# A change to a kernel

A Trainium2 kernel in Tile. Each change is traced through the code before it is run; then its result is given, and at the end why.

## The inputs

From the reference program:

~~~python
D_MODEL = 1024
BATCH = 1
SEQ = 2048
DEPTH = 1
GRID_W = 64
CTX_LEN = 256
EPS = 1e-6
N_MOD = 6
D_MIX = D_MODEL
D_GROUP = D_MIX // 4
HY_WIDTH = D_GROUP
HY_ORDER = 2
HY_SHORT = 3
HY_FREQS = 16
HY_EMB = 1 + 2 * HY_FREQS
HY_FFN = 64
HY_SIN_FREQ = 1.0
HY_DECAY_MIN = 3.07
HY_DECAY_MAX = 15.35
S5_WIDTH = D_GROUP
S5_H = 16
S5_G = S5_WIDTH // S5_H
S5_P = 64
S5_DT_MIN = 0.001
S5_DT_MAX = 0.1
POOL_WIDTH = D_GROUP
POOL_WINDOWS = (2, 4, 8, 16)
POOL_GC = POOL_WIDTH // len(POOL_WINDOWS)
ATT_HEAD_DIM = 64
ATT_Q_HEADS = D_GROUP // ATT_HEAD_DIM
ATT_KV_HEADS = 2
ATT_Q_PER_KV = ATT_Q_HEADS // ATT_KV_HEADS
ATT_SCALE = 1.0 / math.sqrt(ATT_HEAD_DIM)
ROPE_AXIS_DIM = ATT_HEAD_DIM // 2
ROPE_THETA = 10000.0
Q_BLOCK = 128
D_FF = 4 * D_MODEL
IN_COLS = 3 * HY_WIDTH + S5_WIDTH + POOL_WIDTH + ATT_Q_HEADS * ATT_HEAD_DIM + 2 * ATT_KV_HEADS * ATT_HEAD_DIM
kernel_name = "hybrid_parallel_heads_diffusion_block"
~~~

The reference program's inputs, by name, type and shape:

~~~text
x: float32 [1, 2048, 1024]
c: float32 [1, 1024]
ctx: float32 [1, 256, 1024]
c_ctx: float32 [1024]
mod_w: float32 [1, 1024, 6144]
mod_b: float32 [1, 6144]
norm_pre_mix: float32 [1, 1024]
norm_post_mix: float32 [1, 1024]
norm_pre_mlp: float32 [1, 1024]
norm_post_mlp: float32 [1, 1024]
w_in: float32 [1, 1024, 1792]
w_out: float32 [1, 1024, 1024]
hy_conv_w: float32 [1, 3, 768]
hy_conv_b: float32 [1, 768]
hy_ffn_w1: float32 [1, 33, 64]
hy_ffn_b1: float32 [1, 64]
hy_ffn_w2: float32 [1, 64, 64]
hy_ffn_b2: float32 [1, 64]
hy_ffn_w3: float32 [1, 64, 1024]
hy_decay: float32 [1, 2, 2, 256]
hy_bias: float32 [1, 2, 256]
s5_a_re: float32 [1, 2, 16, 64]
s5_a_im: float32 [1, 2, 16, 64]
s5_log_dt: float32 [1, 2, 16]
s5_b_re: float32 [1, 2, 16, 64, 16]
s5_b_im: float32 [1, 2, 16, 64, 16]
s5_c_re: float32 [1, 2, 16, 16, 64]
s5_c_im: float32 [1, 2, 16, 16, 64]
s5_d: float32 [1, 256]
s5_glu_w: float32 [1, 256, 256]
s5_glu_b: float32 [1, 256]
pool_w: float32 [1, 4, 64, 64]
pool_scale: float32 [1, 256]
att_q_norm: float32 [1, 64]
att_k_norm: float32 [1, 64]
mlp_w1: float32 [1, 1024, 4096]
mlp_w2: float32 [1, 4096, 1024]
~~~

## The kernel

This version passes the check below. Parts that the changes do not touch are left out, as marked.

~~~python
import math
from contextlib import ExitStack
import numpy as np
import concourse.bass as bass
import concourse.tile as tile
from concourse import mybir
F32 = mybir.dt.float32
F32R = mybir.dt.float32r
AF = mybir.ActivationFunctionType
ALU = mybir.AluOpType
AX = mybir.AxisListType
L = 2048
LC = 256
LT = L + LC
D = 1024
KD = D // 128
DFF = 4096
EPS = 1e-6
MAGIC = 12582912.0
TWO_PI = (6.28125, 2029.0 / 2 ** 20, 2 * math.pi - 6.28125 - 2029.0 / 2 ** 20)
HPI = 3.1415925
TURN = 6.283185
# ... lines 23 to 81 left out
def load(nc, pool, src, name, eng=None):
    t = pool.tile(list(src.shape), F32, name=name)
    (eng or nc.sync).dma_start(t, src)
    return t
def hyena_filters(nc, tc, psum, a, k_d):
    with tc.tile_pool(name="hf", reuse_waits="tile", bufs=1) as P:
# ... lines 88 to 91 left out
        h2 = P.tile([128, 32, 128], F32, name="hh2")
        nc.gpsimd.memset(h2, 0.0)
        w3 = P.tile([128, 512], F32, name="hw3")
        dec = P.tile([128, 512], F32, name="hdec")
        with tc.tile_pool(name="hff", reuse_waits="tile", bufs=2) as F:
            feats = F.tile([66, 2048], F32, name="feats", bufs=1)
# ... lines 98 to 104 left out
            h1 = F.tile([128, 2048], F32, name="hh1", bufs=1)
            for i in range(4):
                cols = slice(512 * i, 512 * i + 512)
                for layer in range(2):
                    u = F.tile([128, 512], F32, name="hu")
                    ps = psum.tile([128, 512], F32, tag=("pa", "ps")[layer], name="ps", bufs=2)
# ... lines 111 to 118 left out
                    k = F.tile([128, 512], F32, name="hk")
# ... lines 120 to 125 left out
        with tc.tile_pool(name="hf2", reuse_waits="tile", bufs=2) as P2:
            mz = P2.tile([128, 32, 128], F32, name="mzk", bufs=1)
            for i in range(4):
                nc.sync.dma_start(mz[:, 8 * i:8 * i + 8], a["hy_MZ"][:, 8 * i:8 * i + 8])
            def time_domain(i, tk):
                o, h = divmod(i, 2)
                cs = slice(256 * o + 128 * h, 256 * o + 128 * h + 128)
                for j in range(8):
                    ps = psum.tile([128, 4, 128], F32, tag="pa", name="ps", bufs=2)
                    e = P2.tile([128, 4, 128], F32, name="hexp")
# ... lines 136 to 144 left out
            def spectrum(i, tk):
                o, h = divmod(i, 2)
                yk = P2.tile([128, 32, 128], F32, name="yk", bufs=1)
                tags = ("ps", "pa") if i == 3 else ("ps", "ps")
                for j in range(8):
                    ps = psum.tile([128, 16, 32], F32, tag=tags[j % 2], name="ps", bufs=2)
# ... lines 151 to 153 left out
                for j in range(8):
                    qs = slice(4 * j, 4 * j + 4)
                    ps = psum.tile([128, 4, 128], F32, tag=tags[j % 2], name="ps", bufs=2)
# ... lines 157 to 162 left out
            for i in range(5):
                tk = P2.tile([128, 128, 32], F32, name="tk") if i < 4 else None
# ... lines 165 to 172 left out
def hyena_conv(nc, tc, psum, a, C, k_d, zn, gates, finish):
    with tc.tile_pool(name="hc", reuse_waits="tile", bufs=1) as P, tc.tile_pool(name="hc2", reuse_waits="tile", bufs=2) as P2, \
            tc.tile_pool(name="hc3", reuse_waits="tile", bufs=2) as P3:
# ... lines 176 to 178 left out
        sgn = P.tile([128, 1], F32, name="sgn")
        nc.gpsimd.memset(sgn[lo], -1.0)
        nc.gpsimd.memset(sgn[hi], 1.0)
        for o in range(2):
            zq = P2.tile([64, 256, 32], F32, tag="big", name="zq")
            for cb in range(2):
                for j in range(8):
                    ps = psum.tile([64, 4, 128], F32, tag="ps", name="ps")
                    for k in range(4):
                        nc.tensor.transpose(ps[:, k], zn[cb].rearrange("p (t1 t2) -> p t2 t1", t2=32)[:, 4 * j + k], C["id"])
                    nc.scalar.activation(zq[:, 128 * cb:128 * cb + 128, 4 * j:4 * j + 4], ps.rearrange("p t c -> p c t"), AF.Copy)
                    yield 1.0
            s2 = P2.tile([128, 32, 256], F32, tag="big", name="s2")
            for j in range(16):
                ps = psum.tile([128, 16, 32], F32, tag="ps", name="ps")
# ... lines 194 to 197 left out
            v = P2.tile([128, 32, 256], F32, tag="big", name="v")
            def product(j):
                qs = slice(2 * j, 2 * j + 2)
                mz = P3.tile([128, 2, 128], F32, name="mz")
                nc.sync.dma_start(mz, a["hy_MZ"][:, qs])
                gg = P3.tile([128, 2, 128], F32, name="gg", bufs=3)
                nc.sync.dma_start(gg, a["hy_G"][:, qs])
                kk = P3.tile([128, 2, 2, 256], F32, name="kk")
                for i in range(2):
                    for h in (lo, hi):
                        nc.sync.dma_start(kk[h, i], k_d[o, i, :, qs])
                if j == 0:
                    nc.sync.dma_start(kk[64:65, 0, 0], k_d[o, 1, 0:1, 0])
                    nc.gpsimd.memset(kk[0:1, 1, 0], 0.0)
                    nc.gpsimd.memset(kk[64:65, 1, 0], 0.0)
                zp = psum.tile([128, 2, 256], F32, tag="ps", name="ps")
                for k in range(2):
                    nc.tensor.matmul(zp[:, k], lhsT=mz[:, k], rhs=s2[:, 2 * j + k], start=True, stop=True)
                zs = P3.tile([128, 2, 256], F32, name="zs")
                nc.scalar.activation(zs, zp, AF.Copy)
                w = P3.tile([128, 2, 256], F32, name="w")
                nc.vector.scalar_tensor_tensor(w, zp, sgn, kk[:, 0], op0=ALU.mult, op1=ALU.mult)
                zx = P3.tile([128, 2, 256], F32, name="zx")
                nc.gpsimd.tensor_tensor(zx[hi], zs[lo], kk[lo, 1], ALU.mult)
                nc.gpsimd.tensor_tensor(zx[lo], zs[hi], kk[hi, 1], ALU.mult)
                nc.vector.tensor_tensor(w, w, zx, ALU.add)
                return w, gg
            def back(j, w, gg):
                vp = psum.tile([128, 2, 256], F32, tag="ps", name="ps")
                for k in range(2):
                    nc.tensor.matmul(vp[:, k], lhsT=gg[:, k], rhs=w[:, k], start=True, stop=True)
                nc.scalar.activation(v[:, 2 * j:2 * j + 2], vp, AF.Copy)
            held = None
            for j in range(17):
                nxt = product(j) if j < 16 else None
                if held:
                    back(j - 1, *held)
                held = nxt
                yield 4.4
            vt = P2.tile([128, 32, 256], F32, tag="big", name="vt")
            def turned(j):
                cs = slice(16 * j, 16 * j + 16)
                nc.vector.transpose(vt[:, :, cs].rearrange("p t c -> p c t"), v[:, :, cs].rearrange("p q c -> p c q"))
            def gated(cb, z, j):
                zo = z.rearrange("p (t1 t2) -> p t2 t1", t2=32)
                ps = psum.tile([128, 8, 64], F32, tag="ps", name="ps")
                for k in range(8):
                    nc.tensor.matmul(ps[:, k], lhsT=vt[:, 8 * j + k, 128 * cb:128 * cb + 128], rhs=bm, start=True, stop=True)
                nc.vector.tensor_tensor(zo[:, 8 * j:8 * j + 8], ps, zo[:, 8 * j:8 * j + 8], ALU.mult)
            zn = [gates(o, cb) for cb in range(2)]
            for j in range(20):
                if j < 16:
                    turned(j)
                if 10 <= j < 18 and j % 2:
                    gated(0, zn[0], (j - 11) // 2)
                yield 2.6
                if j >= 18:
                    gated(1, zn[1], 2 * j - 36)
                    yield 2.6
                    gated(1, zn[1], 2 * j - 35)
                    yield 2.6
            if o == 1:
                for cb in range(2):
                    finish(cb, zn[cb])
def hyena_inputs(w1, b1, w2, b2, w3, decay, fbias):
    f = np.float32
# ... lines 264 to 282 left out
def exp_exact(nc, pool, x, out, shape, tag):
    v = nc.vector
    k = pool.tile(shape, F32, tag=tag + "k", name=tag + "k")
    m = pool.tile(shape, F32, tag=tag + "m", name=tag + "m")
    q = pool.tile(shape, F32, tag=tag + "q", name=tag + "q")
# ... lines 288 to 304 left out
def cmul(eng, pool, out, x, y, shape, tag):
    t = pool.tile(shape, F32, tag=tag + "t", name=tag + "t")
    u = pool.tile(shape, F32, tag=tag + "u", name=tag + "u")
    b = lambda v: v.unsqueeze(1).to_broadcast(shape)
    eng.tensor_tensor(t, b(x[:, 0]), y, ALU.mult)
    eng.tensor_tensor(u, b(x[:, 1]), y, ALU.mult)
    eng.tensor_tensor(out[:, 0], t[:, 0], u[:, 1], ALU.subtract)
    eng.tensor_tensor(out[:, 1], t[:, 1], u[:, 0], ALU.add)
def powers(eng, pool, z, n, tag):
    k = 1
    while k < n - 1:
        m = min(k, n - 1 - k)
        sh = [128, 2, 16, m]
        cmul(eng, pool, z[:, :, :, k + 1:k + 1 + m], z[:, :, :, 1:1 + m], z[:, :, :, k:k + 1].to_broadcast(sh), sh, f"{tag}{m}")
        k += m
def unit_modulus(eng, pool, z, shape, tag):
    t = pool.tile(shape, F32, tag=tag + "t", name=tag + "t")
    eng.tensor_tensor(t, z, z, ALU.mult)
    eng.tensor_tensor(t[:, 0], t[:, 0], t[:, 1], ALU.add)
    eng.tensor_scalar(t[:, 0], t[:, 0], -0.5, 1.5, op0=ALU.mult, op1=ALU.add)
    eng.tensor_tensor(z, z, t[:, 0].unsqueeze(1).to_broadcast(shape), ALU.mult)
def s5_inputs(a_re, a_im, log_dt, b_re, b_im, c_re, c_im, d, glu_b):
    f = np.float32
    cols = lambda t: t.transpose(0, 2, 1).reshape(128, 16)
    bt = [t.transpose(0, 2, 1, 3).reshape(128, 16, 16) for t in (b_re, b_im)]
    ct = [t.transpose(0, 3, 1, 2).reshape(128, 16, 16) for t in (c_re, c_im)]
    eye = np.tile(np.eye(16, dtype=f), (8, 1))
    return dict(s5_are=cols(a_re), s5_aim=cols(a_im), s5_ldt=np.repeat(log_dt, 64, axis=0),
                s5_b=np.stack(bt, 1), s5_c=np.stack(ct, 1), s5_d=d.reshape(2, 128).T, s5_eye=eye,
                s5_glub=glu_b.reshape(2, 128).T)
def s5_tables(nc, tc, psum, a, C, la_d, tab_d, g_d):
    V, G = nc.vector, nc.gpsimd
    with tc.tile_pool(name="st", reuse_waits="tile", bufs=1, side="right") as P, \
            tc.tile_pool(name="st2", reuse_waits="tile", bufs=2, side="right") as P2:
        are = load(nc, P, a["s5_are"], "sare")
# ... lines 340 to 346 left out
        T = lambda n, s=S: P.tile(list(s), F32, name=n)
# ... lines 348 to 392 left out
        for _ in range(3):
# ... lines 394 to 429 left out
        GT = P.tile([128, 2, 2, 16, 16], F32, name="sGT")
        tp = [psum.tile([128, 16, 2, 16], F32, tag="st", name="ps", bufs=2) for _ in range(2)]
        for j in range(8):
            gs = slice(2 * j, 2 * j + 2)
            wt = P2.tile([128, 2, 4, 128], F32, name="swt", bufs=1)
            ro = P2.tile([128, 2, 2, 256], F32, name="sro", bufs=1)
            fr, fn, u, v = [P2.tile([128, 2, 17, 16], F32, name=f"sf{i}", bufs=1) for i in range(4)]
# ... lines 437 to 453 left out
            wr, wi = [P2.tile([128, 2, 16, 16], F32, name=f"sw{i}", bufs=1) for i in range(2)]
            u, v = [P2.tile([128, 2, 17, 16], F32, name=f"sf{i}", bufs=1)[:, :, 0:16] for i in (2, 3)]
# ... lines 456 to 462 left out
            for g in range(2):
                ps = psum.tile([128, 4, 128], F32, tag="ss", name="ps", bufs=1)
                for i, w in enumerate((wr, wi)):
                    for q in range(2):
                        nc.tensor.transpose(ps[:, 2 * i + q], w[:, g, 8 * q:8 * q + 8].rearrange("p s h -> p (s h)"), C["id"])
# ... lines 468 to 472 left out
        for gh in range(2):
            ps = psum.tile([128, 2, 2, 128], F32, tag="ss", name="ps", bufs=1)
            for d in range(2):
                for q in range(2):
                    nc.tensor.transpose(ps[:, d, q], GT[:, q, d, 8 * gh:8 * gh + 8].rearrange("p g h -> p (g h)"), C["id"])
            pv = ps.rearrange("p d q (k h) -> p d (q k) h", h=16)
            gt = P.tile([128, 31, 16], F32, name="sgt")
# ... lines 480 to 485 left out
def s5_main(nc, tc, psum, a, C, la_d, tab_d, g_d, U, finish, side):
    V, G = nc.vector, nc.gpsimd
    with tc.tile_pool(name="sm", reuse_waits="tile", bufs=1) as P:
# ... lines 489 to 491 left out
        Y = P.tile([128, 16, 256], F32, name="sY")
        lo, hi = slice(0, 64), slice(64, 128)
        C2, L2 = [128, 2, 160], [128, 2, 128]
        with tc.tile_pool(name="sm1", reuse_waits="tile", bufs=1) as Q, tc.tile_pool(name="sm2", reuse_waits="tile", bufs=2) as P2:
            la, ea, eb = [load(nc, Q, t, f"srt{i}") for i, t in enumerate(la_d)]
            gv = g_d.rearrange("a (g h) n -> h (a g) n", h=16)
            def states(g):
                tb = P2.tile([128, 512], F32, name="stab")
                nc.sync.dma_start(tb, tab_d[:, g, 0:512])
                E = P2.tile(C2, F32, name="sE")
                et = P2.tile([128, 2, 2, 160], F32, name="sEt", bufs=1)
# ... lines 503 to 509 left out
                ps = psum.tile(C2, F32, tag="ps", name="ps")
# ... lines 511 to 514 left out
                t = P2.tile([128, 2, 2, 160], F32, name="sxt")
                for i in range(2):
                    V.tensor_tensor(t[:, i], ps, E[:, i:i + 1].to_broadcast(C2), ALU.mult)
                x = P2.tile(C2, F32, name="sxs")
                G.tensor_tensor(x[:, 0], t[:, 0, 0], t[:, 1, 1], ALU.add)
                G.tensor_tensor(x[:, 1], t[:, 0, 1], t[:, 1, 0], ALU.subtract)
                st = P2.tile(C2, F32, name="sst")
# ... lines 522 to 527 left out
                u = P2.tile([128, 2, 2, 128], F32, name="svt")
                for i in range(2):
                    V.tensor_tensor(u[:, i], st[:, :, lat], E[:, i:i + 1, lat].to_broadcast(L2), ALU.mult)
                vv = P2.tile(L2, F32, name="svv", bufs=4)
# ... lines 532 to 534 left out
            def readout(gp, vvs):
                T = P2.tile([128, 2, 384], F32, name="sT")
                for s in range(8):
                    nc.sync.dma_start(T[16 * s:16 * s + 16], gv[:, 2 * gp:2 * gp + 2, (7 - s) * 16:(31 - s) * 16])
                tb = P2.tile([128, 2, 512], F32, name="stab2")
                nc.sync.dma_start(tb, tab_d[:, 2 * gp:2 * gp + 2, 512:])
                py = psum.tile([128, 2, 256], F32, tag="ps", name="ps")
# ... lines 542 to 561 left out
        with tc.tile_pool(name="sm3", reuse_waits="tile", bufs=1) as Q:
            gT = [Q.tile([128, L], F32, name=f"sgT{i}") for i in range(2)]
            for hb in range(2):
                for q in range(4):
                    ps = psum.tile([128, 4, 128], F32, tag="ps", name="ps")
                    for i in range(4):
                        nc.tensor.transpose(ps[:, i], Y[:, 4 * q + i, 128 * hb:128 * hb + 128], C["id"])
# ... lines 569 to 574 left out
            for hb in range(2):
                for t in range(4):
                    yo = Q.tile([128, 512], F32, name="syo", bufs=2)
                    ts = slice(512 * t, 512 * t + 512)
                    ps = psum.tile([128, 512], F32, tag="ps", name="ps")
# ... lines 580 to 590 left out
def rsqrt(nc, pool, v, y, n, tag):
    V = nc.vector
    t = pool.tile([128, n], F32, tag=tag + "t", name=tag + "t", bufs=3)
    V.tensor_scalar(t.bitcast(I32), v.bitcast(I32), 1, None, op0=ALU.logical_shift_right)
    V.tensor_scalar(y.bitcast(I32), t.bitcast(I32), -1.0, float(0x5F3759DF), op0=ALU.mult, op1=ALU.add)
    for _ in range(3):
        V.tensor_tensor(t, v, y, ALU.mult)
        V.scalar_tensor_tensor(t, t, -0.5, y, op0=ALU.mult, op1=ALU.mult)
        V.scalar_tensor_tensor(y, t, 1.5, y, op0=ALU.add, op1=ALU.mult)
def row_rstd(nc, pool, halves, rs, tag):
    V = nc.vector
    st = pool.tile([128, 2, 6], F32, tag=tag + "s", name=tag + "s", bufs=3)
    mv = pool.tile([128, 2], F32, tag=tag + "m", name=tag + "m", bufs=3)
    for i in range(2):
        V.bn_stats(st[:, i], halves[i])
    V.bn_aggr(mv, st)
    V.scalar_tensor_tensor(mv[:, 0:1], mv[:, 0:1], mv[:, 0:1], mv[:, 1:2], op0=ALU.mult, op1=ALU.add)
    V.tensor_scalar(mv[:, 0:1], mv[:, 0:1], EPS, None, op0=ALU.add)
    rsqrt(nc, pool, mv[:, 0:1], rs, 1, tag)
def split(nc, src, hi, lo, hi_eng, lo_eng):
    if hi_eng is nc.scalar:
        nc.scalar.activation(hi, src, AF.Copy)
    else:
        hi_eng.tensor_copy(hi, src)
    lo_eng.tensor_tensor(lo, src, hi.bitcast(F32), ALU.subtract)
def mm3(nc, out, lh, ll, rh, rl, start, stop, onto=False):
    nc.tensor.matmul(out, lhsT=lh, rhs=rh, start=start, stop=False, skip_group_check=onto)
    nc.tensor.matmul(out, lhsT=lh, rhs=rl, start=False, stop=False, skip_group_check=onto)
    nc.tensor.matmul(out, lhsT=ll, rhs=rh, start=False, stop=stop, skip_group_check=onto)
def mod_first(nc, tc, psum, Q, a, C, ab, sc):
    if True:
        mb = load(nc, Q, a["mod_bc"], "mbc")
        gp = load(nc, Q, a["g_pre"], "gpre")
        for h in range(2):
            row = Q.tile([2, 2, 512], F32, name="mrow")
            for j in range(2):
                ps = psum.tile([2, 512], F32, tag="mp", name="ps", bufs=1)
                c0 = 1024 * h + 512 * j
                for k in range(8):
                    w = Q.tile([128, 512], F32, name="mw", bufs=3)
# ... lines 631 to 635 left out
            pt = psum.tile([128, 8, 2], F32, tag="mp", name="ps", bufs=1)
            for j in range(8):
                nc.tensor.transpose(pt[:, j], row[:, j // 4, 128 * (j % 4):128 * (j % 4) + 128], C["id"][0:2, 0:2])
# ... lines 639 to 642 left out
W_COLS = ((1024, 1280), (1280, 1792), (0, 512), (512, 1024))
def load_w_in(nc, Q, a, g, bufs):
    c0, c1 = W_COLS[g]
    for k in range(8):
        t = Q.tile([128, c1 - c0], F32, name="wst", bufs=bufs)
        nc.sync.dma_start(t, a["w_in"][128 * k:128 * k + 128, c0:c1])
        yield t
def split_w_in(nc, P, g, k, t, w):
    c0, c1 = W_COLS[g]
    h = P.tile([128, c1 - c0], F32R, name=f"wh{g}{k}")
    l = P.tile([128, c1 - c0], F32R, name=f"wl{g}{k}")
    split(nc, t, h, l, nc.scalar, nc.vector if g == 1 and k % 2 else nc.gpsimd)
    w.append((k, c0, c1, h, l))
def norm_block(nc, P, src, bufs):
    x = P.tile([128, D], F32, name="x", tag="x", bufs=bufs)
    for rows, sl in src:
        nc.sync.dma_start(x[sl], rows)
    rs = P.tile([128, 1], F32, name="rs", bufs=4)
    row_rstd(nc, P, [x[:, 0:512], x[:, 512:1024]], rs, "rr")
    nc.scalar.activation(x, x, AF.Copy, scale=rs)
    return x
def project(nc, tc, psum, xs, a, C, w, ab, edges, cT_d, pT_d, uT_d, qk_d, v_d):
    V, G = nc.vector, nc.gpsimd
    col = lambda i: lambda k, c0, c1: next(e[i][:, c0 - e[1]:c1 - e[1]] for e in w if e[0] == k and e[1] <= c0 < e[2])
    wh, wl = col(3), col(4)
    with tc.tile_pool(name="pj", reuse_waits="tile", bufs=1) as P, tc.tile_pool(name="pj2", reuse_waits="tile", bufs=2) as P2:
# ... lines 669 to 671 left out
        def make_hT(xs, s):
            n = 128 * len(xs)
            hT = []
            with tc.high_priority():
                for k in range(8):
                    ps = psum.tile([128, 512], F32, tag="ps", name="ps")
                    for i, x in enumerate(xs):
                        nc.tensor.transpose(ps[:, 128 * i:128 * i + 128], x[:, 128 * k:128 * k + 128], C["id"])
                    h = P2.tile([128, 512], F32, name="h")
                    nc.scalar.activation(h[:, :n], ps[:, :n], AF.Identity, bias=ab[:, s, 1, k:k + 1], scale=ab[:, s, 0, k:k + 1])
                    hh = P2.tile([128, 2, 512], F32R, name="hT", bufs=HT)
# ... lines 683 to 685 left out
        def mm_ct(ps, hT, c0, n):
            for k in range(8):
                mm3(nc, ps, wh(k, c0, c0 + 128), wl(k, c0, c0 + 128), hT[k][:, 0, :n], hT[k][:, 1, :n], k == 0, k == 7)
        def mm_tc(ps, hT, i, c0, c1):
            ts = slice(128 * i, 128 * i + 128)
            for k in range(8):
                mm3(nc, ps, hT[k][:, 0, ts], hT[k][:, 1, ts], wh(k, c0, c1), wl(k, c0, c1), k == 0, k == 7)
        def s_part(hT, nsub, c0, nc_):
            ut = P.tile([64, 16, 8, 16], F32, name="ut", bufs=1)
            per = 128 // nc_
            for i in range(nsub):
                ps = psum.tile([128, 256], F32, tag="ps", name="ps")
                mm_tc(ps, hT, i, 1024, 1280)
                for j in range(per):
                    nc.scalar.activation(ut[0:nc_, :, per * i + j],
                                         ps[nc_ * j:nc_ * j + nc_].rearrange("p (g h) -> p g h", h=16), AF.Copy)
            nc.sync.dma_start(uT_d[c0:c0 + nc_], ut[0:nc_].rearrange("p g s h -> p (g s h)"))
        def qk_post(src, nh, h0, blk, dst):
            sh = [128, nh, 64]
            q = P2.tile(sh, F32, name="q", tag="q")
            sq = P2.tile(sh, F32, name="sq", tag="sq", bufs=1)
            nc.scalar.activation(q, src, AF.Copy)
            G.tensor_tensor(sq, q, q, ALU.mult)
            ms = P2.tile([128, nh], F32, name="ms", tag=f"ms{nh}")
            rs = P2.tile([128, nh], F32, name="qrs", tag=f"qrs{nh}")
# ... lines 711 to 715 left out
            if blk is not None:
# ... lines 717 to 721 left out
                t2 = P2.tile(sh, F32, name="qt", tag="qt", bufs=1)
# ... lines 723 to 729 left out
        def latent_tile(t, hT):
            for i in range(4):
                blk = 4 * t + i
                ps = psum.tile([128, 512], F32, tag="ps", name="ps")
                mm_tc(ps, hT, i, 1280, 1792)
                vv = P2.tile([128, 128], F32, name="vv")
# ... lines 736 to 741 left out
            for b in range(6):
                ps = psum.tile([128, 8, 64], F32, tag="ps", name="ps")
                mm_ct(ps, hT, 128 * b, 512)
                y = P.tile([128, 64, 8], F32, name="y", bufs=2)
# ... lines 746 to 757 left out
            for b in range(2):
                ps = psum.tile([128, 8, 64], F32, tag="ps", name="ps")
                mm_ct(ps, hT, 768 + 128 * b, 512)
                y = P.tile([128, 64, 8], F32, name="y", bufs=2)
                nc.scalar.activation(y.rearrange("p c s -> p s c"), ps, AF.Copy)
                nc.sync.dma_start(pT_d[:, b, 512 * t:512 * t + 512], y.rearrange("p c s -> p (c s)"))
                yield 5
        def ctx_tile(hT):
            s_part(hT, 2, 0, 32)
            for i in range(2):
                blk = 16 + i
                ps = psum.tile([128, 256], F32, tag="ps", name="ps")
                mm_tc(ps, hT, i, 1536, 1792)
                vv = P2.tile([128, 128], F32, name="vv")
                nc.scalar.activation(vv, ps[:, 128:256], AF.Copy)
                nc.sync.dma_start(v_d[:, blk], vv)
                qk_post(ps[:, 0:128].rearrange("p (h d) -> p h d", d=64), 2, 4, None, qk_d[:, blk, 4:6])
        def latent_rows(t):
            xv = a["x"].rearrange("(t c s) d -> t s c d", t=4, s=8)[t]
            return [[(xv[2 * i], slice(0, 64)), (xv[2 * i + 1], slice(64, 128))] for i in range(4)]
# ... lines 778 to 782 left out
NB = LT // 128
HT = 8
PB = 7
P4 = 6
LEAD = 5
def attention(nc, tc, psum, P, a, C, qk_d, v_d, yT_d):
    V, G = nc.vector, nc.gpsimd
    pS = lambda: psum.tile([128, 512], F32, tag="pS", name="pS", bufs=2)
    pT = lambda shape: psum.tile(shape, F32, tag="pT", name="pT", bufs=3)
    flat = lambda t: t.rearrange("p a b -> p (a b)").bitcast(F32)
    def keys(kv):
        KT, VV = [], []
        for c in range(5):
            nb = 4 if c < 4 else 2
            kt = P.tile([128, 512], F32R, name="KT", bufs=7)
            KT.append(kt)
            k = P.tile([128, 4, 64], F32, name="kin", bufs=2)
            nc.sync.dma_start(k[:, :nb], qk_d[:, 4 * c:4 * c + nb, 4 + kv])
            kk = P.tile([128, 4, 2, 64], F32R, name="kk", bufs=1)
            nc.scalar.activation(kk[:, :nb, 0], k[:, :nb], AF.Copy)
            V.tensor_tensor(kk[:, :nb, 1], k[:, :nb], kk[:, :nb, 0].bitcast(F32), ALU.subtract)
            ps = pT([128, 4, 128])
            for i in range(nb):
                nc.tensor.transpose(ps[:, i], flat(kk[:, i]), C["id"])
            nc.scalar.activation(kt[:, :128 * nb], ps[:, :nb].rearrange("p a b -> p (a b)"), AF.Copy)
            v = P.tile([128, 4, 64], F32, name="vin", bufs=1)
            nc.sync.dma_start(v[:, :nb], v_d[:, 4 * c:4 * c + nb, 64 * kv:64 * kv + 64])
            vv = P.tile([128, 4, 2, 64], F32R, name="VV", bufs=6)
            nc.scalar.activation(vv[:, :nb, 0], v[:, :nb], AF.Copy)
            G.tensor_tensor(vv[:, :nb, 1], v[:, :nb], vv[:, :nb, 0].bitcast(F32), ALU.subtract)
            VV += [vv[:, i].rearrange("p a b -> p (a b)") for i in range(nb)]
        return KT, VV
    def head_scores(QT, h, KT, rinv):
        mx = P.tile([128, 6], F32, name="mx", bufs=6)
        sm = P.tile([128, 4], F32, name="sm", bufs=6)
        ch = []
        for j in range(5):
            n = 512 if j < 4 else 256
            s = pS()
            for i in range(2):
                nc.tensor.matmul(s[:, :n], lhsT=QT[:, h, i], rhs=KT[j][:, :n], start=i == 0, stop=i == 1)
            if j == 4:
                ch.append((P.tile([128, 256], F32, name="p4", bufs=P4), 256))
            elif j % 2 == 0:
                ch.append((P.tile([128, 1024], F32, name="p", bufs=PB), 1024))
            p = ch[-1][0]
            c0 = 512 * j - 1024 * (j // 2)
            V.tensor_scalar(p[:, c0:c0 + n], s[:, :n], 1.0, -3.0e38, op0=ALU.mult, op1=ALU.max,
                            accum_out=mx[:, j:j + 1])
            if j < 4:
                yield None
        V.tensor_reduce(mx[:, 5:6], mx[:, 0:5], axis=AX.X, op=ALU.max, negate=True)
        yield [c[0] for c in ch]
        for j, (p, n) in enumerate(ch):
            nc.scalar.activation(p[:, :n], p[:, :n], AF.Exp, bias=mx[:, 5:6], accum_out=sm[:, j:j + 1])
            if j < 2:
                yield None
        V.reduce_sum(sm[:, 3:4], sm[:, 0:3], axis=AX.X)
        V.reciprocal(rinv[:, h:h + 1], sm[:, 3:4])
    def score_stream():
        late = iter(())
        for kv, qb in units:
            if kv not in kvs:
                kvs[kv] = keys(kv)
            KT = kvs[kv][0]
            q = P.tile([128, 2, 64], F32, name="qin", bufs=2)
            nc.sync.dma_start(q, qk_d[:, qb, 2 * kv:2 * kv + 2])
            qq = P.tile([128, 2, 2, 2, 64], F32R, name="qq", bufs=1)
            G.tensor_copy(qq[:, :, 0, 0], q)
            G.tensor_copy(qq[:, :, 0, 1], q)
            for i in range(2):
                G.tensor_tensor(qq[:, :, 1, i], q, qq[:, :, 0, 0].bitcast(F32), ALU.subtract)
            ps = pT([128, 2, 2, 128])
            for h in range(2):
                for i in range(2):
                    nc.tensor.transpose(ps[:, h, i], flat(qq[:, h, i]), C["id"])
            QT = P.tile([128, 2, 2, 128], F32R, name="QT", bufs=2)
            nc.scalar.activation(QT, ps, AF.Copy, scale=0.125)
            rinv = P.tile([128, 2], F32, name="rinv", bufs=4)
            pr = []
            ready.append((pr, rinv))
            for h in range(2):
                g = head_scores(QT, h, KT, rinv)
                for _ in range(5):
                    c = next(g)
                    next(late, None)
                    yield
                pr.append(c)
                late = g
        for _ in late:
            pass
    units = [(kv, qb) for kv in range(2) for qb in range(16)]
    kvs = {0: keys(0)}
    ready = []
# ... lines 877 to 879 left out
    for u, (kv, qb) in enumerate(units):
        VV = kvs[kv][1]
        if u % 2 == 0:
            o2 = psum.tile([128, 2, 256], F32, tag="po", name="po", bufs=1)
        o = o2[:, u % 2]
        for b2 in range(NB // 2):
# ... lines 886 to 888 left out
            pr, rinv = ready[u]
            tp = pT([128, 2, 2, 128])
            for b in range(2):
                c, i = divmod(2 * b2 + b, 8)
                for h in range(2):
                    nc.tensor.transpose(tp[:, b, h], pr[h][c][:, 128 * i:128 * i + 128], C["id"])
            tv = tp.rearrange("p b h q -> p b (h q)")
            if b2 in (4,):
                pf = P.tile([128, 2, 256], F32, name="pf", bufs=1)
                nc.scalar.activation(pf, tv, AF.Copy)
                pt = P.tile([128, 2, 2, 256], F32R, name="ptg", bufs=1)
                split(nc, pf, pt[:, 0], pt[:, 1], V, G)
            else:
                pt = P.tile([128, 2, 2, 256], F32R, name="pt", bufs=3)
                split(nc, tv, pt[:, 0], pt[:, 1], nc.scalar, V)
            for b in range(2):
                kb = 2 * b2 + b
                for i in range(2):
                    nc.tensor.matmul(o, lhsT=VV[kb], rhs=pt[:, i, b], start=kb == 0 and i == 0,
                                     stop=kb == NB - 1 and i == 1)
            yield 1.3
        if u % 2 == 0:
            continue
        r = pT([64, 2, 256])
        for j in range(2):
            for h in range(2):
                nc.tensor.matmul(r[:, j, 128 * h:128 * h + 128], lhsT=ready[u - 1 + j][1][:, h:h + 1].to_broadcast([128, 64]),
                                 rhs=C["id"], is_transpose=True, start=True, stop=True)
        t = P.tile([64, 3, 2, 256], F32, name="olo", bufs=1)
        nc.scalar.activation(t[:, 0], o2[64:128], AF.Copy)
# ... lines 919 to 922 left out
        if i == 1:
            yT = P.tile([64, 2, 512], F32, name="yT", bufs=1)
# ... lines 925 to 932 left out
def pool_mixer(nc, tc, psum, P, a, C, pT_d, finish):
    V, G = nc.vector, nc.gpsimd
# ... lines 935 to 938 left out
    M = 512
    N = M + 16
    for b in range(2):
        for t in range(4):
            u = P.tile([128, N], F32, name="pu")
# ... lines 944 to 950 left out
            w = [P.tile([128, N], F32, name=f"pw{i}") for i in range(2)]
            src, dst = w
            G.tensor_tensor(src[:, 1:], u[:, 0:N - 1], u[:, 1:], ALU.add)
            def dbl(dst, src, r, lo):
                G.tensor_tensor(dst[lo:, 2 * r:N - 2 * r + 1], src[lo:, r:N - 3 * r + 1], src[lo:, 3 * r:N - r + 1], ALU.add)
# ... lines 956 to 968 left out
            y = P.tile([128, M], F32, name="py")
            ps = psum.tile([128, M], F32, tag="ps", name="ps")
# ... lines 971 to 974 left out
def mod_sums(nc, tc, a, sc, acc_d):
    with tc.tile_pool(name="mr", reuse_waits="tile", bufs=1, side="right") as Q:
        for part in range(8):
            acc = Q.tile([128, 512], F32, name="macc", bufs=1)
            c0 = 2048 + 512 * part
            for k in range(8):
                w = Q.tile([128, 512], F32, name="mw2", bufs=3)
# ... lines 982 to 988 left out
def mod_rest(nc, tc, psum, P, a, C, acc_d, rows_d, cols_d):
    V = nc.vector
    ones = P.tile([128, 128], F32, name="ones")
# ... lines 992 to 994 left out
    cols = P.tile([128, 2, 8], F32, name="mcols")
    for part in (3, 4, 2, 5):
        if part in (3, 4):
            pc = psum.tile([128, 8], F32, tag="ps", name="ps")
        for h in range(2):
            hs = slice(512 * h, 512 * h + 512)
            acc = P.tile([128, 512], F32, name="mac2")
            nc.sync.dma_start(acc, acc_d[:, 2 * part + h - 4])
            if part in (2, 5):
                r = int(part == 5)
                gr = P.tile([128, 512], F32, name="gr")
                nc.sync.dma_start(gr, a["g_post"][:, r, hs])
                mbr = P.tile([1, 512], F32, name="mbr")
                nc.sync.dma_start(mbr, a["mod_br"][:, r, hs])
                ps = psum.tile([128, 512], F32, tag="ps", name="ps")
# ... lines 1010 to 1022 left out
def load_w_out(nc, P, Q, a):
    wh = P.tile([128, 8, D], F32R, name="owh")
    wl = P.tile([128, 8, D], F32R, name="owl")
    for k in range(8):
        for h in range(2):
            hs = slice(512 * h, 512 * h + 512)
            w = Q.tile([128, 512], F32, name="ow", bufs=2)
            nc.sync.dma_start(w, a["w_out"][128 * k:128 * k + 128, hs])
            split(nc, w, wh[:, k, hs], wl[:, k, hs], (nc.scalar, nc.gpsimd)[h], nc.gpsimd)
        yield 3
    return wh, wl
def mix_out(nc, P, psum, PI, H, a, C, w, rows_d, cols_d, mT_d, x1_d, h2_d, t_d, raw):
    V, G = nc.vector, nc.gpsimd
# ... lines 1036 to 1038 left out
    def block(blk):
        ts = slice(128 * blk, 128 * blk + 128)
        m = PI.tile([128, 8, 128], F32, name="m", bufs=2)
        nc.sync.dma_start(m, mT_d[:, :, ts])
        mh = PI.tile([128, 2, 8, 128], F32R, name="mh", bufs=2)
        split(nc, m, mh[:, 0], mh[:, 1], nc.scalar, V)
        x = P.tile([128, D], F32, name="xr", bufs=2)
        nc.sync.dma_start(x, a["x"][ts])
        ps = [psum.tile([128, 512], F32, tag="ps", name="ps") for _ in range(2)]
# ... lines 1048 to 1051 left out
        rs = P.tile([128, 1], F32, name="ors", bufs=4)
        row_rstd(nc, P, ps, rs, "ro")
        y = P.tile([128, D], F32, name="x1", bufs=2)
# ... lines 1055 to 1059 left out
        rs2 = P.tile([128, 1], F32, name="ors2", bufs=4)
        row_rstd(nc, P, [y[:, 0:512], y[:, 512:1024]], rs2, "ro")
        xn = P.tile([128, D], F32, name="xn", bufs=3)
        nc.scalar.activation(xn, y, AF.Copy, scale=rs2)
        return xn
    def turn(t, xs):
        for k in range(0, 8, 2):
            ps = psum.tile([128, 2, 256], F32, tag="pt", name="pt", bufs=2)
            for i in range(2):
                for j in range(2):
                    nc.tensor.transpose(ps[:, i, 128 * j:128 * j + 128], xs[j][:, 128 * (k + i):128 * (k + i) + 128], C["id"])
            for i in range(2):
                h = P.tile([128, 256], F32, name="h2", bufs=3)
                nc.scalar.activation(h, ps[:, i], AF.Identity, bias=cols[:, 0, k + i:k + i + 1], scale=cols[:, 1, k + i:k + i + 1])
                nc.sync.dma_start(h2_d[:, k + i, 256 * t:256 * t + 256], h)
# ... lines 1075 to 1085 left out
EARLY = ("a", "c", "t2", "t1")
HB = ("a", "b", "c", "d")
HT4 = ("t1", "t2", "t3", "t4")
def h_block(h2_d, half, x, j, n=1):
    i = HB.index(x)
    k = j + 4 * (i // 2)
    return h2_d[:, k if n == 1 else slice(k, k + n), 1024 * half + 512 * (i % 2):1024 * half + 512 * (i % 2) + 512]
def mlp_sums(nc, Q, h2_d, t_d, half, j):
    V = nc.vector
    t = {}
    for i, x in enumerate(HB):
        if i % 2 == 0:
            both = Q.tile([128, 2, 512], F32, name="hl", bufs=2)
# ... lines 1099 to 1107 left out
def mlp_first(nc, Q, P, h2_d, t_d, j, hb):
    V, A = nc.vector, nc.scalar
    t = {}
    for i, x in enumerate(HB):
        if i % 2 == 0:
            both = Q.tile([128, 2, 512], F32R, name="hl", bufs=2)
        t[x] = both[:, i % 2].bitcast(F32)
        nc.sync.dma_start(t[x], h_block(h2_d, 0, x, j))
    def put(n, s):
        if j % 2 == 0:
            hb.setdefault(n, []).append(P.tile([128, 2, 2, 512], F32R, name="he", bufs=8))
        hh = hb[n][j // 2][:, :, j % 2]
        split(nc, s, hh[:, 0], hh[:, 1], A, V)
# ... lines 1121 to 1131 left out
def mlp_operand(nc, Q, P, h2_d, t_d, half, n):
    r = []
    for j in (0, 2):
        s = Q.tile([128, 2, 512], F32, name="hl", bufs=2)
        nc.sync.dma_start(s, h_block(h2_d, half, n, j, 2) if n in HB else t_d[half, :, HT4.index(n), j:j + 2])
        hh = P.tile([128, 2, 2, 512], F32R, name="he" if n in EARLY else "hb", bufs=8 if n in EARLY else 6)
        split(nc, s, hh[:, 0], hh[:, 1], nc.scalar, nc.vector)
        r.append(hh)
    return r
def raw_w1(nc, P, a, f):
    return [(P.tile([128, 8, 128], F32, name="w1r", bufs=2), a["mlp_w1"][2 * f + i]) for i in range(2)]
def mlp_up(nc, tc, psum, Q, HL, RW, H, hb, raw, a, h2_d, t_d, m_d, late, first, left):
    V, G, A = nc.vector, nc.gpsimd, nc.scalar
    chunks = [(half, f) for half in range(2) for f in range(16)]
    state = {}
    def operand(half, n):
        if n not in hb[half]:
            hb[half][n] = mlp_operand(nc, HL, H if n in EARLY else late(), h2_d, t_d, half, n)
        return hb[half][n]
    def block(src, lo):
        if first:
            w = first.pop().tile([128, 2, 512], F32R, name="hl", bufs=2).rearrange("p s (k n) -> p s k n", k=4)
        else:
            w = Q.tile([128, 2, 4, 128], F32R, name="w1s", bufs=4)
        split(nc, src, w[:, 0], w[:, 1], A, lo)
        return w
    def product(ps, c, n, w, start):
        h = operand(chunks[c][0], n)
        for k in range(4):
            hk = h[k // 2][:, :, k % 2]
            mm3(nc, ps, w[:, 0, k], w[:, 1, k], hk[:, 0], hk[:, 1], start and k == 0, k == 3, not start)
    def keep(ps):
        t = Q.tile([128, 512], F32, name="pk", bufs=5)
        A.activation(t, ps, AF.Copy)
        return t
    def total(ps, kept):
        t = Q.tile([128, 512], F32, name="mu", bufs=6)
        V.tensor_tensor(t, ps, kept, ALU.add)
        A.activation(t, t, AF.Relu)
        A.activation(t, t, AF.Square)
        return t
    def summed(x, y, eng, op, name, shape, bufs):
        t = Q.tile(shape, F32, name=name, bufs=bufs)
        eng.tensor_tensor(t, x, y, op)
        return t
    def begin(c):
# ... lines 1178 to 1187 left out
        s["X"] = psum.tile([128, 512], F32, tag="ps", name="X")
        product(s["X"], c, "a", block(s["w"][0], G), True)
        s["p1"] = keep(s["X"])
    def middle(c):
# ... lines 1192 to 1195 left out
        Y = psum.tile([128, 512], F32, tag="ps", name="Y")
# ... lines 1197 to 1202 left out
        s["Z"] = psum.tile([128, 512], F32, tag="ps", name="Z")
        product(s["Z"], c, "t1", block(s1, V), True)
        s["s"] = ws(a11, a21, ALU.subtract), ws(a12, s2, ALU.subtract)
    def seventh(c):
        s = state[c]
        s3, s["s4"] = s["s"]
        product(s["X"], c, "t3", block(s3, V), False)
        u3 = keep(s["X"])
        s["c22"] = total(s["Z"], u3)
    def end(c):
# ... lines 1213 to 1215 left out
        c21 = Q.tile([128, 512], F32, name="mu", bufs=6)
# ... lines 1217 to 1220 left out
        def ms(x, y, op):
            t = late().tile([128, 512], F32, name="mt", bufs=6)
            V.tensor_tensor(t, x, y, op)
            return t
# ... lines 1225 to 1249 left out
def mlp_down(nc, tc, psum, RW, WA, H, Q, a, rows_d, x1_d, m_d, out):
    V, A = nc.vector, nc.scalar
# ... lines 1252 to 1254 left out
    bank = lambda tag, b: psum.tile([128, 512], F32, tag=tag, name="acc" + tag, bufs=b)
    pt = [psum.tile([128, 2, 256], F32, tag="pt", name="pt", bufs=2).rearrange("p a b -> p (a b)") for _ in range(2)]
    ps = [psum.tile([128, 512], F32, tag="ps", name="ps") for _ in range(6)]
    X, Z = pt + ps[0:2], ps[2:6]
    def block(src):
        w = H.tile([128, 2, 2, 512], F32R, name="he", bufs=8)
        split(nc, src, w[:, 0], w[:, 1], A, V)
        return w
    def w_block(q, s, h):
        t = Q.tile(B3, F32, name="w2r", bufs=7) if h else WA.tile(B3, F32, name=("w2a", "hl")[s], bufs=2)
        nc.sync.dma_start(t, w2[q, s, :, :, 512 * h:512 * h + 512])
        return t
    loads = [0]
    def m_block(half, p, q):
        t = RW[loads[0] // 2 % 2].tile([128, 8, 128], F32, name="w1r", bufs=2).rearrange("p a b -> p (a b)").rearrange(
            "p (k n) -> p k n", k=2)
        loads[0] += 1
        nc.sync.dma_start(t, m_d[half, p, :, 2 * q:2 * q + 2])
        return t
    def minus(x, y, t=None):
        if t is None:
            t = Q.tile(B3, F32, name="w2t", bufs=4)
        V.tensor_tensor(t, x, y, ALU.subtract)
        return t
    def square_sum(y, ss, h, eng=V):
        sq = Q.tile([128, 512], F32, name="msq", bufs=1)
        A.activation(sq, y, AF.Square, accum_out=ss)
        eng.tensor_tensor(y, y, rows[:, 512 * h:512 * h + 512], ALU.mult)
    def root(ss, n, tag):
        v = Q.tile([128, n], F32, name="mv" + tag, bufs=2)
        rs = Q.tile([128, n], F32, name="mrs" + tag, bufs=2)
        V.tensor_tensor(v, ss[:, 0], ss[:, 1], ALU.add)
        V.tensor_scalar(v, v, 1.0 / D, EPS, op0=ALU.mult, op1=ALU.add)
        rsqrt(nc, Q, v, rs, n, "rm" + tag)
        return rs
    def x_rows(t0, x=None):
        if x is None:
            x = Q.tile([128, D], F32, name="xf", bufs=3)
        nc.sync.dma_start(x, x1_d[t0:t0 + 128])
        return x
    def result(t0, y, rs, x=None):
        ts = slice(t0, t0 + 128)
        x = x_rows(t0) if x is None else x
        for h in range(2):
            hs = slice(512 * h, 512 * h + 512)
            V.scalar_tensor_tensor(x[:, hs], y[h], rs, x[:, hs], op0=ALU.mult, op1=ALU.add)
        nc.sync.dma_start(out[ts], x)
    def finish(half, t, acc, xs=(None,) * 4, eng=V):
        ss = Q.tile([128, 2, 4], F32, name="mss", bufs=2)
        for b in range(4):
            for h in range(2):
                square_sum(acc[t, h][b], ss[:, h, b:b + 1], h, eng)
            yield
        rs = root(ss, 4, "4")
        for b in range(4):
            result(1024 * half + 512 * t + 128 * b, [acc[t, h][b] for h in range(2)], rs[:, b:b + 1], xs[b])
            yield
    def both(*gens):
        for g in gens:
            yield from g
    rest = iter(())
    for half in range(2):
        acc = {}
        for pair in range(4):
            qs = (2 * pair, 2 * pair + 1)
            last = half == 1 and pair == 3
            def add(key, src, b):
                if b == 0 and pair == 0 and key not in acc:
                    acc[key] = []
                if pair == 0 and len(acc[key]) == b:
                    acc[key].append(Q.tile([128, 512], F32, name="acc", bufs=24))
                    A.activation(acc[key][b], src[b], AF.Copy)
                else:
                    V.tensor_tensor(acc[key][b], src[b], acc[key][b], ALU.add)
            def product(p, w, dst, start, keys, outer=False, after=None):
                ms = [None, None]
                ws = [None, None]
# ... lines 1332 to 1360 left out
            if last:
                product(2, b22, Z, False, [(0, 1)])
                flat = lambda t: t.rearrange("p a b -> p (a b)")
                rest = finish(half, 0, acc, [None] * 3 + [x_rows(1024 * half + 384, flat(Q.tile(B3, F32, name="w2t", bufs=4)))],
# ... lines 1365 to 1367 left out
                ss = Q.tile([128, 2, 4], F32, name="mss", bufs=2)
                xs = [x_rows(1024 * half + 512 + 128 * b, flat(Q.tile(B3, F32, name="w2r", bufs=7)))
                      for b in range(4)]
                product(6, t3, X, False, [(1, 1)], after=lambda b: square_sum(acc[1, 1][b], ss[:, 1, b:b + 1], 1))
                def end(b):
                    square_sum(acc[1, 0][b], ss[:, 0, b:b + 1], 0)
                    rs = root(ss[:, :, b:b + 1], 1, "1")
                    result(1024 * half + 512 + 128 * b, [acc[1, h][b] for h in range(2)], rs, xs[b])
# ... lines 1376 to 1384 left out
def s5_load_u(nc, tc, psum, C, P, uT_d):
    U = P.tile([128, 16, 320], F32, name="U")
    with tc.tile_pool(name="ul", reuse_waits="tile", bufs=2) as Q:
        c0 = 0
        for n in (32, 128, 128):
            ut = Q.tile([128, 16, 128], F32, name="utl")
            nc.sync.dma_start(ut[0:n], uT_d[c0:c0 + n].rearrange("p (a b) -> p a b", a=16))
            for j in range(4):
                ps = psum.tile([128, 4, 128], F32, tag="ps", name="ps")
                for i in range(4):
                    nc.tensor.transpose(ps[:, i, 0:n], ut[0:n, 4 * j + i], C["id"][0:n, 0:n])
# ... lines 1396 to 1401 left out
    live = [[0.0, total, g] for total, g in streams]
    held = []
# ... lines 1404 to 1409 left out
        held = []
# ... lines 1411 to 1414 left out
def build(ctx, tc, a):
    nc = tc.nc
    V = nc.vector
    PS = bass.MemoryType.PSUM
    pool = lambda n, **k: tc.tile_pool(name=n, **{"bufs": 1, "reuse_waits": "tile", **k})
    cp = ctx.enter_context(pool("const"))
    dp = ctx.enter_context(tc.tile_pool(name="scratch", bufs=1, space=bass.MemoryType.DRAM))
    dram = lambda n, s: dp.tile(s, F32, name=n)
    ident = load(nc, cp, a["ident"], "ident")
    C = {"id": ident}
# ... lines 1425 to 1431 left out
    qk_d = dram("qk_d", [128, 18, 6, 64])
# ... lines 1433 to 1443 left out
    edges = cp.tile([128, 6, 2, 4], F32, name="edges")
    ab = cp.tile([128, 2, 2, 8], F32, name="ab")
# ... lines 1446 to 1450 left out
                def side_work():
                    yield from mod_first(nc, tc, psum, Q, a, C, ab, sc)
                    for k, t in enumerate(load_w_in(nc, Q, a, 0, 1)):
                        split_w_in(nc, W, 0, k, t, w)
                        yield 1
                    for t in load_w_in(nc, R, a, 1, 8):
                        raw.append(t)
                        yield 1
                    cv = a["ctx"].rearrange("(c s) d -> s c d", s=8)
                    xs.extend(norm_block(nc, XP, [(cv[4 * i + j], slice(32 * j, 32 * j + 32)) for j in range(4)], 2)
                              for i in range(2))
# ... lines 1462 to 1476 left out
    def conv_in(P, cw, blk):
        y = P.tile([128, L], F32, name="cin", bufs=2)
        nc.sync.dma_start(y, cT_d[:, blk])
        yv = y.rearrange("p (t k) -> p t k", k=512)
        for o, i, w in ((yv[:, 1:4, 0], edges[:, blk, 1, 0:3], 0), (yv[:, 0:3, 511], edges[:, blk, 0, 1:4], 2)):
            V.scalar_tensor_tensor(o, i, cw[:, blk, w:w + 1], o, op0=ALU.mult, op1=ALU.add)
        return y
    weights = []
    def background(psum):
        with pool("pm") as M, pool("su") as P:
            U = s5_load_u(nc, tc, psum, C, P, uT_d)
            def side():
                yield from pool_mixer(nc, tc, psum, M, a, C, pT_d, lambda b, ts, t: nc.sync.dma_start(mT_d[:, 4 + b, ts], t))
                yield from mod_rest(nc, tc, psum, M, a, C, acc_d, rows_d, cols_d)
# ... lines 1491 to 1514 left out
                    def late():
                        if not lates:
                            lates.append(more.enter_context(pool("mv")))
                        return lates[0]
                    def ended():
                        turn()
                        norm.close()
# ... lines 1522 to 1524 left out
def host_inputs(x, c, ctx, c_ctx, mod_w, mod_b, norm_pre_mix, norm_post_mix, norm_pre_mlp, norm_post_mlp,
# ... lines 1526 to 1543 left out
    r["qk_gain"] = np.repeat(np.concatenate([np.tile(att_q_norm[0][perm], 4), np.tile(att_k_norm[0][perm], 2)])[None], 128, axis=0)
# ... lines 1545 to 1570 left out
def kernel(**inputs):
# ... lines 1572 to 1575 left out
    a = {k: nc.dram_tensor(k, v.shape, F32, kind="ExternalInput").ap() for k, v in arrays.items()}
    a["out"] = nc.dram_tensor("out", (L, D), F32, kind="ExternalOutput").ap()
# ... lines 1578 to 1584 left out
~~~

## The check

Each version is built for the chip and then run in the instruction-level simulator with its race detector on. The run must end, and the outputs must be finite and agree with the reference within bounds. A version can fail by a data race, a semaphore race, a deadlock, NaN or inf, wrong values, a read of memory that it has not written, or a refusal by the build. The simulator fills memory that was never written with NaN and refuses most reads of bytes that still belong to an earlier tile. Tile gives a tile its slot at its first write; tiles of one tag take their slots in the order in which the code first writes them, while other ready work may be reordered; a deadlock over slots is found when the kernel is built. The race detector takes semaphore waits and drains, with what follows from them, as order. Queue order serves between TensorE's matmuls and transposes, except in the row-tile case below; on another engine it does not order a compute instruction's write after an earlier compute instruction's read, whatever the distance. It also counts as data races, when nothing orders them, two engines on one PSUM bank and 32-partition quadrant, reads included; two matmuls from different row tiles of one tiling mode into one bank and quadrant; and two Pool instructions in which different Q7 cores both read or both write the same 16 partitions, the cores being counted from each operand's start partition. A wait on an engine's compute instruction covers its earlier compute instructions. Most reads of SBUF or PSUM bytes last written under another tensor's name are refused, padding included.

## Change 1, to the kernel above

~~~diff
--- before.py
+++ after.py
@@ -248,8 +248,8 @@
             for j in range(20):
                 if j < 16:
                     turned(j)
-                if 10 <= j < 18 and j % 2:
-                    gated(0, zn[0], (j - 11) // 2)
+                if 13 <= j < 17:
+                    gated(0, zn[0], j - 13)
                 yield 2.6
                 if j >= 18:
                     gated(1, zn[1], 2 * j - 36)
@@ -842,8 +842,8 @@
     def score_stream():
         late = iter(())
         for kv, qb in units:
-            if kv not in kvs:
-                kvs[kv] = keys(kv)
+            if qb == 14 and kv + 1 not in kvs and kv + 1 < 2:
+                kvs[kv + 1] = keys(kv + 1)
             KT = kvs[kv][0]
             q = P.tile([128, 2, 64], F32, name="qin", bufs=2)
             nc.sync.dma_start(q, qk_d[:, qb, 2 * kv:2 * kv + 2])
~~~

### Trace

1. The diff, hunk by hunk.
 - `hyena_conv`: `gated(0, zn[0], ...)` moves from j = 11, 13, 15, 17 to j = 13, 14, 15, 16. It touches PSUM tag `ps` of that stream, `vt`, `bm` and `zn[0]`. Shapes are unchanged.
 - `score_stream`: `keys(kv + 1)` is called at `qb == 14` of kv 0, where before it was called at kv 1, qb 0. It touches tags `KT` (bufs=7), `VV` (6), `kin` (2), `kk` (1), `vin` (1) and PSUM `pT` (3).

2. Hunk 1, indices. The old argument (j - 11)//2 gives 0, 1, 2, 3. The new j - 13 gives 0, 1, 2, 3 for j = 13, 14, 15, 16. Each call covers `zo[:, 8 * j:8 * j + 8]`, so t2 = 0 to 31 is covered once, as before. `gated(1, ...)` still runs 0, 1 at j = 18 and 2, 3 at j = 19.

3. Hunk 1, is `vt` written before it is read? `gated(0, ...)` reads `vt[:, 8 * j + k, 0:128]`. `turned(j)` writes columns 16j to 16j+15 for all t, so columns 0:128 are complete after `turned(7)`, and the first call is now at j = 13. The transposes and matmuls sit on different engines, with waits generated from the traced accesses. `turned(13)` precedes the first call in the code, and its columns 208:224 are outside the read range. The hunk holds.

4. Hunk 1, PSUM. Each `gated` takes one [128, 8, 64] tile, 2 KiB or one bank, and its only reader is the following `tensor_tensor`. Neighbouring calls on consecutive trips can at most wait for that reader, which depends on nothing later. Vector reads one PSUM input and writes SBUF, as before.

5. Hunk 2, names and indices. `kvs = {0: keys(0)}` exists at the start. At kv 0, qb 14, key 1 is absent and 1 < 2, so `keys(1)` runs. At kv 1, qb 14, `kv + 1 < 2` is false. Every `kvs[kv]` lookup therefore finds its entry, and there is no KeyError.

6. Hunk 2, KT slots. Does `keys(1)` fit beside live `keys(0)` tiles? `keys(0)` writes five `KT` tiles, K0 to K4. `keys(1)` writes five more, N0 to N4. With bufs=7, N0 and N1 take the two free slots, and N2 needs the slot of a `keys(0)` tile. The readers of those are `nc.tensor.matmul(s[:, :n], lhsT=QT[:, h, i], rhs=KT[j][:, :n], ...)`. Before the change, all kv 0 units had traced their score matmuls when `keys(1)` was called: the five `next(g)` per head pass all five j, and `late` holds only the exp part. Now units (0,14) and (0,15) trace theirs after `keys(1)`, and they read K0 to K4. No slot of K0 to K4 can be released before those matmuls.

7. Could the scheduler simply run those matmuls first, since other ready work may be reordered? They need `QT` of unit (0,14), which comes from `ps = pT([128, 2, 2, 128])`, its transposes and `nc.scalar.activation(QT, ps, ...)`. That `pT` tile is coded after the five `pT` tiles of `keys(1)`, so its first write follows theirs.

8. Walking `pT` with 3 slots through `keys(1)`:
 - c = 0 and c = 1: the transposes fill a slot, `nc.scalar.activation(kt[:, :128 * nb], ps...)` writes N0 and N1, and the slots come back.
 - c = 2: the transposes fill a slot, but the activation into N2 waits for a KT slot, so the `pT` slot stays held.
 - c = 3 and c = 4: `kk` is released by its transposes, so these can fill the other two slots. Their copies write N3 and N4, behind N2 in tag order.
 - Unit (0,14): its `pT` tile needs a fourth slot, and none is free.

9. The cycle is: N2 waits for a `keys(0)` tile's release; that waits for the score matmuls of (0,14) and (0,15); those wait for `QT`; `QT` waits for a `pT` slot; all three wait for the copies into N2, N3 and N4. Nothing outside breaks it. Earlier `tp` tiles of the consumer come before in the tag and only drain, and later ones queue behind.

10. VV, for completeness. With bufs=6, the second new `VV` needs a slot whose readers include `lhsT=VV[kb]` of unit (0,15). That unit consumes `tp` tiles from `pT` and scores of (0,15), both behind the same blockage. This is a second cycle. Lines 877 to 879 and 886 to 888 are left out, but score work for (0,14) and (0,15) is traced after `keys(1)` whatever they hold.

11. Weighing. Hunk 1 is harmless. Hunk 2 needs ten KT tiles live with seven slots, and the reads that would free them lie behind a full `pT` tag. The cycle follows from slot counts and tag order on every schedule, so the build should find a deadlock over slots before any simulation.

Verdict before the run: it deadlocks (chance of passing: 3 in 100).

### Result

The version deadlocked.

~~~text
DeadlockException: Deadlock detected!
Tile vin_10007 (needed by I-10008, InstDMACopy from kernel.py::809) is waiting for a slot of tag 'vin' (without tag= or offset=, a tile's tag is its name) of pool 'at' (bufs=1); all of that tag's slots are held by vin_9990.
Tile VV_9992 (needed by I-9993, InstActivation from kernel.py::811) is waiting for a slot of tag 'VV' (without tag= or offset=, a tile's tag is its name) of pool 'at' (bufs=6); all of that tag's slots are held by VV_5769, VV_5786, VV_5803, VV_5820, VV_5835, VV_9975.
Tile qq_10273 (needed by I-10274, InstTensorCopy from kernel.py::851) is waiting for a slot of tag 'qq' (without tag= or offset=, a tile's tag is its name) of pool 'at' (bufs=1); all of that tag's slots are held by qq_10046.
Tile qin_10793 (needed by I-10794, InstDMACopy from kernel.py::849) is waiting for a slot of tag 'qin' (without tag= or offset=, a tile's tag is its name) of pool 'at' (bufs=2); all of that tag's slots are held by qin_10271, qin_10573.
Tile KT_9995 (needed by I-10006, InstActivation from kernel.py::807) is waiting for a slot of tag 'KT' (without tag= or offset=, a tile's tag is its name) of pool 'at' (bufs=7); all of that tag's slots are held by KT_5755, KT_5772, KT_5789, KT_5806, KT_5823, KT_9961, KT_9978.
Tile pT_10051 (needed by I-10052, InstMatmult from kernel.py::858) is waiting for a slot of tag 'pT' (without tag= or offset=, a tile's tag is its name) of pool 'psB' (bufs=3); all of that tag's slots are held by pT_10001, pT_10018, pT_10035.
If the tiles on a line above must be live at the same time, raise bufs= for their tag or give some of them another tag.
  line 1578, in kernel: with tile.TileContext(nc, schedule_with_timeline_sim=True) as tc, ExitStack() as ctx:
~~~

## Why change 1 failed

Another version passed the same check. Against the failing version:

~~~diff
--- before.py
+++ after.py
@@ -790,28 +790,30 @@
     pS = lambda: psum.tile([128, 512], F32, tag="pS", name="pS", bufs=2)
     pT = lambda shape: psum.tile(shape, F32, tag="pT", name="pT", bufs=3)
     flat = lambda t: t.rearrange("p a b -> p (a b)").bitcast(F32)
-    def keys(kv):
-        KT, VV = [], []
+    def key_piece(kv, c):
+        nb = 4 if c < 4 else 2
+        kt = P.tile([128, 512], F32R, name="KT", bufs=7)
+        k = P.tile([128, 4, 64], F32, name="kin", bufs=2)
+        nc.sync.dma_start(k[:, :nb], qk_d[:, 4 * c:4 * c + nb, 4 + kv])
+        kk = P.tile([128, 4, 2, 64], F32R, name="kk", bufs=1)
+        nc.scalar.activation(kk[:, :nb, 0], k[:, :nb], AF.Copy)
+        V.tensor_tensor(kk[:, :nb, 1], k[:, :nb], kk[:, :nb, 0].bitcast(F32), ALU.subtract)
+        ps = pT([128, 4, 128])
+        for i in range(nb):
+            nc.tensor.transpose(ps[:, i], flat(kk[:, i]), C["id"])
+        nc.scalar.activation(kt[:, :128 * nb], ps[:, :nb].rearrange("p a b -> p (a b)"), AF.Copy)
+        return kt
+    def values(kv):
+        VV = []
         for c in range(5):
             nb = 4 if c < 4 else 2
-            kt = P.tile([128, 512], F32R, name="KT", bufs=7)
-            KT.append(kt)
-            k = P.tile([128, 4, 64], F32, name="kin", bufs=2)
-            nc.sync.dma_start(k[:, :nb], qk_d[:, 4 * c:4 * c + nb, 4 + kv])
-            kk = P.tile([128, 4, 2, 64], F32R, name="kk", bufs=1)
-            nc.scalar.activation(kk[:, :nb, 0], k[:, :nb], AF.Copy)
-            V.tensor_tensor(kk[:, :nb, 1], k[:, :nb], kk[:, :nb, 0].bitcast(F32), ALU.subtract)
-            ps = pT([128, 4, 128])
-            for i in range(nb):
-                nc.tensor.transpose(ps[:, i], flat(kk[:, i]), C["id"])
-            nc.scalar.activation(kt[:, :128 * nb], ps[:, :nb].rearrange("p a b -> p (a b)"), AF.Copy)
             v = P.tile([128, 4, 64], F32, name="vin", bufs=1)
             nc.sync.dma_start(v[:, :nb], v_d[:, 4 * c:4 * c + nb, 64 * kv:64 * kv + 64])
             vv = P.tile([128, 4, 2, 64], F32R, name="VV", bufs=6)
             nc.scalar.activation(vv[:, :nb, 0], v[:, :nb], AF.Copy)
             G.tensor_tensor(vv[:, :nb, 1], v[:, :nb], vv[:, :nb, 0].bitcast(F32), ALU.subtract)
             VV += [vv[:, i].rearrange("p a b -> p (a b)") for i in range(nb)]
-        return KT, VV
+        return VV
     def head_scores(QT, h, KT, rinv):
         mx = P.tile([128, 6], F32, name="mx", bufs=6)
         sm = P.tile([128, 4], F32, name="sm", bufs=6)
@@ -842,9 +844,12 @@
     def score_stream():
         late = iter(())
         for kv, qb in units:
-            if qb == 14 and kv + 1 not in kvs and kv + 1 < 2:
-                kvs[kv + 1] = keys(kv + 1)
+            if kv not in kvs:
+                kvs[kv] = keyt.pop(), values(kv)
             KT = kvs[kv][0]
+            turn = kv == 0 and qb == 15
+            if turn:
+                keyt.append([key_piece(1, c) for c in range(2)])
             q = P.tile([128, 2, 64], F32, name="qin", bufs=2)
             nc.sync.dma_start(q, qk_d[:, qb, 2 * kv:2 * kv + 2])
             qq = P.tile([128, 2, 2, 2, 64], F32R, name="qq", bufs=1)
@@ -863,16 +868,19 @@
             ready.append((pr, rinv))
             for h in range(2):
                 g = head_scores(QT, h, KT, rinv)
-                for _ in range(5):
+                for j in range(5):
                     c = next(g)
                     next(late, None)
+                    if turn and h and j < 3:
+                        keyt[0].append(key_piece(1, j + 2))
                     yield
                 pr.append(c)
                 late = g
         for _ in late:
             pass
     units = [(kv, qb) for kv in range(2) for qb in range(16)]
-    kvs = {0: keys(0)}
+    kvs = {0: ([key_piece(0, c) for c in range(5)], values(0))}
+    keyt = []
     ready = []
     yield 10
     stream = score_stream()
~~~

The change calls `keys(kv + 1)` at `qb == 14` of kv 0. Units (0,14) and (0,15) still have to read `rhs=KT[j][:, :n]` there. With `bufs=7`, the five old `KT` tiles leave two slots, taken by KT_9961 and KT_9978. The third piece, KT_9995, waits.

The transposes of pieces 2, 3 and 4 fill all three `pT` slots (pT_10001, pT_10018, pT_10035), whose copies go into the blocked `KT` tiles. Unit (0,14) needs pT_10051 to form `QT`. Without `QT` its score matmuls cannot run, and they must run before any old `KT` slot is released. That closes the cycle. The lines for `qq`, `qin`, `VV` and `vin` are waits behind it.

The rule is Tile's slot counts with first writes of a tag in code order, given by the check text; the message shows the holders.

The kernel before the change called `keys(1)` only at kv 1, after every kv 0 score matmul had been traced. The repair cures the cycle: `range(2)` puts two pieces in the free slots before the last unit's `QT`. `key_piece(1, j + 2)` under `turn and h and j < 3` then comes after the last read of old tile j. `values(kv)` returns to the kv 1 turn.

On a chip. The build stops while the instructions are being ordered, so no program exists and nothing reaches a chip.

The trace in hindsight. The forecast was right. Steps 6 to 9 decided it: ten `KT` tiles against seven slots, with three `pT` slots held by pieces 2, 3 and 4. The message lists exactly those holders.

Step 10 is false in "This is a second cycle". No `pT` or score work of units (0,14) and (0,15) depends on the new `VV` tiles of kv 1, so VV_9992 waits only for the kv 0 units, through (0,15), and is a victim of the `KT` cycle. Its count, five old tiles plus one new, is right. The passing version still lets `values(1)` wait for old `VV` slots, without a cycle.

The result settles the doubt over left-out lines 877 to 879 and 886 to 888: they do not break the cycle. Hunk 1 did not run in the failing version, but the passing version's diff leaves it in place, so its steps are borne out there.

To carry over. When a loader is moved ahead of the last readers of the tiles it replaces, count the free slots of its tag. Then check whether its blocked copies hold every PSUM slot that those last readers need first.
